# A change to a kernel

A Trainium2 kernel in raw Bass. Each change is traced through the code before it is run; then its result is given, and at the end why.

## The inputs

From the reference program:

~~~python
D_MODEL = 1024
BATCH = 1
SEQ = 1024
DEPTH = 2
CTX_LEN = 256
GRID_W = 64
MIX_W = D_MODEL
FOURIER_W = MIX_W // 4
FOURIER_GROUPS = 4
FOURIER_GD = FOURIER_W // FOURIER_GROUPS
POOL_W = MIX_W // 4
POOL_WINDOWS = (2, 4, 8, 16)
POOL_GD = POOL_W // len(POOL_WINDOWS)
ATTN_W = MIX_W - FOURIER_W - POOL_W
QK_DIM = 64
V_DIM = 2 * QK_DIM
N_HEADS = ATTN_W // V_DIM
QK_W = N_HEADS * 2 * QK_DIM
Q_BLOCK = 128
ROPE_THETA = 10000.0
EPS = 1e-6
A_OFF = 0
B_OFF = A_OFF + FOURIER_W
Q_OFF = B_OFF + POOL_W
K_OFF = Q_OFF + QK_W
V_OFF = K_OFF + QK_W
G_OFF = V_OFF + ATTN_W
IN_W = G_OFF + MIX_W
DEPTH_2 = 1
CHUNK = 64
SUB = 16
N_SUB = CHUNK // SUB
A_HEADS = 8
A_DK = 128
A_KEY = A_HEADS * A_DK
A_DV = D_MODEL // A_HEADS
B_HEADS = 4
B_KEY = D_MODEL // 2
B_DK = B_KEY // B_HEADS
B_DV = D_MODEL // B_HEADS
B_RANK = 16
B_GATE_NORM = 16.0
C_HEADS = 8
C_DK = 128
C_KEY = C_HEADS * C_DK
C_DV = D_MODEL // C_HEADS
C_CONV = 4
C_QKV = 2 * C_KEY + D_MODEL
D_FF = 4 * D_MODEL
def setup_inputs(seed=0):
    out = dict(first_inputs(seed))
    for name, value in second_inputs(seed + 1).items():
        if name != "x":
            out[name + "_2"] = value
    return out
def setup_inputs(seed=0):
    import zlib
    import numpy as np
    out = dict(_drawn_inputs(seed))
    spreads = {}
    factors = {'qk_norm_g': 8.0, 'lam_vecs': 2.81, 'subln_g': 3.789}
    for name, (base, spread) in spreads.items():
        noise = np.random.default_rng([zlib.crc32(name.encode()), seed]).standard_normal(out[name].shape)
        drawn = base * np.exp(spread * noise) if base else spread * noise
        out[name] = jnp.asarray(drawn.astype(out[name].dtype))
    for name, factor in factors.items():
        out[name] = (out[name] * factor).astype(out[name].dtype)
    return out
~~~

## The kernel

This version passes the check below. Parts that the changes do not touch are left out, as marked.

~~~python
from contextlib import ExitStack, contextmanager
import math
import concourse.bass as bass
import concourse.mybir as mybir
F32 = mybir.dt.float32
F32R = mybir.dt.float32r
ALU = mybir.AluOpType
ACT = mybir.ActivationFunctionType
AX = mybir.AxisListType
P = 128
D = 1024
KD = D // P
SEQ, CTX = 1024, 256
NT, NTC = SEQ // P, CTX // P
NTA = NT + NTC
DEPTH = 2
EPS = 1e-6
CH = 512
FW = 256
HEADS, QK, DV = 4, 64, 128
# ... lines 21 to 23 left out
A_HEADS, B_HEADS, C_HEADS = 8, 4, 8
# ... lines 25 to 27 left out
LEVELS = 7
# ... lines 29 to 41 left out
    before = nc.snapshot_sems()
# ... lines 43 to 45 left out
def modulations(C):
    nc, ins = C.nc, C.ins
    NCH = 3 * D // CH
    NB = 4
    N = DEPTH * NCH
    with ExitStack() as st:
        sb = lambda n, s: st.enter_context(nc.sbuf_tensor(f"m_{n}", s, F32))
        sem = lambda n: nc.alloc_semaphore(f"m_{n}")
# ... lines 54 to 63 left out
        ps = st.enter_context(nc.psum_tensor("m_ps", [P, NB, CH], F32))
# ... lines 65 to 72 left out
        s_w = [sem(f"w_loaded{b}") for b in range(NB)]
# ... lines 74 to 83 left out
        def _(sp):
            def load(n):
                l, cols = chunk(n)
# ... lines 87 to 161 left out
        def _(dve):
            def take(n):
                l, cols = chunk(n)
# ... lines 165 to 198 left out
def norm_project(C, tag, x_in, norms, segs, gains=(), next_loads=None):
    nc, ins = C.nc, C.ins
    NB = 8
    SG = 4
    KH = KD // 2
    with ExitStack() as st:
        sb = lambda n, s, dt=F32: st.enter_context(nc.sbuf_tensor(f"{tag}_{n}", s, dt))
        sem = lambda n: nc.alloc_semaphore(f"{tag}_{n}")
        raw = sb("raw", [P, 2, KH, CH])
        wh = sb("wh", [P, 2, KH, CH], F32R)
        wl = sb("wl", [P, 2, KH, CH], F32R)
# ... lines 210 to 212 left out
        sq = sb("sq", [P, D])
        ms = sb("ms", [P, NTA])
        rs = sb("rs", [P, NTA])
        xs = sb("xs", [P, 2, D])
        full = sb("full", [P, 2, KD, P])
        ps = st.enter_context(nc.psum_tensor(f"{tag}_ps", [P, NB, CH], F32))
        pt = ps[:, NB - 2:NB, :].rearrange("p b (k n) -> p (b k) n", n=P)
        s_raw = [sem(f"raw{h}_loaded") for h in range(2)]
        s_wh = [sem(f"hi{h}_ready") for h in range(2)]
        s_wl = [sem(f"lo{h}_ready") for h in range(2)]
# ... lines 223 to 226 left out
        s_st = [sem(f"stored{q}") for q in range(SG)]
# ... lines 228 to 246 left out
            per = len(s["tiles"]) if s["kind"] == "token" else 2 * (CH // P)
# ... lines 248 to 258 left out
        def _(pe):
# ... lines 260 to 265 left out
                            t = s["tiles"][j]
# ... lines 267 to 280 left out
            def first_chunk():
# ... lines 282 to 284 left out
                for j in range(NB - 2):
                    for kh in range(2):
# ... lines 287 to 289 left out
                        if j == 0:
                            pe.wait_ge(s_wl[kh], 1)
# ... lines 292 to 305 left out
            for x, s in enumerate(plan):
                per, group = s["per"], s["group"]
                with pe.Fori(1 if x == 0 else 0, s["steps"]) as i:
                    for b in range(group):
                        c = s["c0"] + group * i + b
                        for kh in range(2):
                            pe.wait_ge(s_wl[kh], c + 1)
# ... lines 313 to 343 left out
        def wait_taken(eng, s, i, u):
            gp = s["group"] * s["per"]
            eng.wait_ge(s_mm, s["n0"] + gp * i + u + 1)
            eng.wait_ge(s_st[u % SG], 16 * (s["n0"] // SG + (gp // SG) * i + u // SG + 1))
        @block.scalar
        def _(act):
            act.sem_inc(s_eA, NB // 2)
            def split(kh, c):
                act.wait_ge(s_raw[kh], 16 * (c + 1))
                act.copy(wh[:, kh], raw[:, kh]).then_inc(s_wh[kh], 1)
# ... lines 354 to 359 left out
            def square(i):
                act.wait_ge(s_xl[i % XB], 16 * (i // XB + 1))
                act.activation(sq[:], xt[:, i % XB, :], ACT.Square, accum_out=ms[:, i:i + 1]).then_inc(s_ms, 1)
                act.drain()
            def shape(i):
# ... lines 365 to 373 left out
                act.copy(part(C.hi, 0, t), full[:, i % 2, 0:KH]).then_inc(s_hA, 1)
# ... lines 375 to 385 left out
        def _(pool):
            def root(i):
                pool.wait_ge(s_ms, i + 1)
                inverse_root(C, pool, rs[:, i:i + 1], ms[:, i:i + 1], D).then_inc(s_rs, 1)
            def rest(i):
                t = normed[i][0]
                pool.wait_ge(s_hA, i + 1)
                pool.tensor_tensor(part(C.lo, 0, t), full[:, i % 2, 0:KH], part(C.hi, 0, t), ALU.subtract).then_inc(s_lA, 1)
# ... lines 394 to 413 left out
        def _(dve):
            dve.sem_inc(s_eD, NB // 2)
            def split(kh, c):
                dve.wait_ge(s_wh[kh], c + 1)
                dve.tensor_tensor(wl[:, kh], raw[:, kh], wh[:, kh], ALU.subtract).then_inc(s_wl[kh], 1)
# ... lines 419 to 421 left out
            def scaled(i):
# ... lines 423 to 425 left out
                dve.tensor_scalar(xs[:, i % 2, :], xt[:, i % XB, :], rs[:, i:i + 1], None, ALU.mult).then_inc(s_xs, 1)
            def shape(i):
# ... lines 428 to 436 left out
                dve.tensor_tensor(part(C.lo, 1, t), full[:, i % 2, KH:], part(C.hi, 1, t), ALU.subtract).then_inc(s_lD, 1)
# ... lines 438 to 452 left out
        def _(sp):
            for q in range(SG):
                sp.sem_inc(s_st[q], 16)
# ... lines 456 to 467 left out
            for on, name in gains:
                sp.dma_start(on[:], ins[name][0].partition_broadcast(P)).then_inc(s_on, 16)
            for kh in range(2):
                sp.wait_ge(s_wl[kh], 1)
# ... lines 472 to 474 left out
            def step(s, i, b, target, chunk):
                c = s["c0"] + s["group"] * i + b
                if target:
                    sp.wait_ge(s_wl[0], c + 2)
                    load(target, 0, chunk)
                for j in range(s["per"]):
# ... lines 481 to 487 left out
                        t = s["tiles"][j]
# ... lines 489 to 492 left out
                    sp.dma_start(dst, stg[:, u % SG, :]).then_inc(s_st[u % SG], 16)
                if target:
                    sp.wait_ge(s_wl[1], c + 2)
                    load(target, 1, chunk)
            for q, s in enumerate(plan):
# ... lines 498 to 500 left out
                for part, a, z in ((0, 0, cut), (1, cut, whole)):
# ... lines 502 to 505 left out
                    if next_loads and (q == 0 or part == 0):
                        for x in range(SG):
                            sp.wait_ge(s_st[x], 16 * ((s["n0"] + z * group * s["per"]) // SG + 1))
# ... lines 509 to 515 left out
            for q in range(SG):
                sp.wait_ge(s_st[q], 16 * (total // SG + 1))
def prepare_space(C, l):
    nc, ins = C.nc, C.ins
    tiles = NT if l == DEPTH - 1 else NTA
    NR = 3
    F = Shared()
    F.NR = NR
    sizes = lambda s: 4 * math.prod(s[1:])
# ... lines 525 to 534 stand in the diff
        sb("kept", [P, kept // 4])
        F.tensors = [sb(n, s) for n, s in own]
        sb("busy", [P, (busy - kept - sum(sizes(s) for n, s in own)) // 4])
        F.tensors += [sb(n, s) for n, s in early]
    ab, dft0, raw, nyq, chan, gq, cg, sg = F.tensors[len(own):]
    sem = lambda n: nc.alloc_semaphore(f"f{l}_{n}")
# ... lines 541 to 545 left out
    def load_dft(sp, g):
        sp.dma_start((dft0, F.tensors[len(own) - 1])[g][:], ins["t_dft_x"][g].rearrange("(k p) n -> p k n", p=P)[:, :, 0:CH]).then_inc(F.s_dft[g], 16)
    F.load_dft = load_dft
    def rows_ab(sp, t0, t1):
        sp.dma_start(ab[:, t0:t1], C.p_dram[t0 * P:t1 * P, 0:2 * FW].rearrange("(t p) n -> p t n", p=P)).then_inc(F.s_ab, 16)
    def first_columns(sp):
# ... lines 552 to 554 left out
        sp.dma_start(gq[:].rearrange("p a b -> p (a b)"),
                     ins["qk_norm_g"][l].rearrange("a b -> (a b)").partition_broadcast(P)).then_inc(F.s_rope, 16)
# ... lines 557 to 563 left out
    def context_rows(sp):
        if tiles > NT:
            rows_ab(sp, NT, tiles)
    F.next_loads = (first_columns, queries_keys, context_rows)
    return F
def prepare(C, l, F):
    nc, ins = C.nc, C.ins
    last = l == DEPTH - 1
    tiles = NT if last else NTA
# ... lines 573 to 581 stand in the diff
        pp = lambda t: ps[:, 2 + t % 2, 0:2 * P].rearrange("p (c n) -> p c n", c=2)
        po = lambda t: ps[:, 2 + at[t] % 2, :]
        pn = lambda c: ps[:, 2 + c, 0:1]
        pr = lambda t: ps[:, t % 2, 0:FW]
# ... lines 586 to 602 left out
        s_p = sem("windows_done")
        s_pc = sem("windows_taken")
        s_o = sem("branch_out")
# ... lines 606 to 611 stand in the diff
        outs = [0, 1, 4, 5, 2, 3, 6, 7] + list(range(NT, tiles))
        at = {t: i for i, t in enumerate(outs)}
        turned = [4, 5, 6, 7]
        def cols(n):
            return (512, 1024) if n >= NT and last else (0, 1024)
        @block.sync
        def _(sp):
            def load_qk(n):
                if n >= NR:
                    sp.wait_ge(s_free, n - NR + 1)
                a, z = cols(n)
# ... lines 623 to 625 left out
            for g in range(4):
                o = QK * (g % 2)
                sp.dma_start(wfb[o:o + QK, g // 2, o:o + QK], ins["w_fourier"][l, g]).then_inc(s_wd, 16)
                sp.dma_start(wpb[o:o + QK, g // 2, o:o + QK], ins["w_pool"][l, g]).then_inc(s_wd, 16)
            sp.dma_start(band[:], ins["t_band"]).then_inc(s_tab, 16)
            sp.dma_start(flip[:], ins["t_flip"]).then_inc(s_tab, 16)
            sp.dma_start(psc[:].rearrange("p a b -> p (a b)"), ins["pool_scale"][l].partition_broadcast(P)).then_inc(s_tab, 16)
            if not last:
                for g in range(2):
# ... lines 635 to 640 stand in the diff
                pe.wait_ge(s_n, n + 1)
                if n >= 2:
                    pe.wait_ge(s_tk, n - 1)
                for c in range(cols(n)[0] // P, 8):
                    mm = pe.transpose(pt(n)[:, c, :], nrm[:, n % 2, c * P:(c + 1) * P], C.ident[:])
                mm.then_inc(s_T, 1)
            def token_dft(d):
# ... lines 648 to 652 left out
                for k in range(NT):
                    mm = pe.matmul(py(d), ab[:, k, c * P:(c + 1) * P], dft[g][:, k, :], start=(k == 0), stop=(k == NT - 1))
# ... lines 655 to 657 left out
            def context_dft(d):
                g, c = d // 2, d % 2
                pe.wait_ge(s_yc, UX + d - 1)
                for k in range(NTC):
                    mm = pe.matmul(py(d)[:, 0:CTX], ab[:, NT + k, c * P:(c + 1) * P], dftc[:, g, k, :], start=(k == 0), stop=(k == NTC - 1))
# ... lines 663 to 685 left out
            def turned_rows(t):
# ... lines 687 to 693 left out
                from_columns(pr(t), lambda g, c: ytx[:, g, c, k:k + P], negated).then_inc(s_r, 1)
            def branch_out(t):
                n = at[t]
                if n < 2:
                    pe.wait_ge(s_pc, tiles)
                else:
                    pe.wait_ge(s_oc, n - 1)
                if t in turned:
                    pe.wait_ge(s_rc, turned.index(t) + 1)
# ... lines 703 to 754 left out
        def _(act):
            def squares(n):
# ... lines 757 to 760 left out
                act.activation(sq[:, n % 2, a:z], raw[:, n % NR, a:z], ACT.Square).then_inc(s_sq, 1)
            def take_qk(n):
# ... lines 763 to 765 left out
                act.copy(C.kT[:, :, n * P:(n + 1) * P], pt(n)[:, 4:8, :]).then_inc(s_tk, 1)
            def take_dft(d):
# ... lines 768 to 771 left out
                act.copy(ytx[:, g, c, 0:CH], py(d)).then_inc(s_yc, 1)
            def take_context_dft(d):
                g, c = d // 2, d % 2
                act.wait_ge(s_y, UX + d + 1)
                act.copy(ytc[:, g, c, :], py(d)[:, 0:CTX]).then_inc(s_yc, 1)
            def take_windows(t):
                act.wait_ge(s_p, t + 1)
                act.copy(mixf[:, t, FW:].rearrange("p (c n) -> p c n", c=2), pp(t)).then_inc(s_pc, 1)
            def take_turned(t):
                act.wait_ge(s_r, turned.index(t) + 1)
                if t >= 6:
                    act.wait_ge(s_o, at[t - 2] + 1)
                act.copy(rev[:, t % 2, :], pr(t)).then_inc(s_rc, 1)
            def take_out(t):
                act.wait_ge(s_o, at[t] + 1)
                act.copy(mixf[:, t, :], po(t)).then_inc(s_oc, 1)
# ... lines 788 to 801 left out
            act.copy(G[:], pg).then_inc(s_gc, 1)
# ... lines 803 to 828 left out
        def _(pool):
            pool.memset(wfb[:], 0.0).then_inc(s_z, 1)
            pool.memset(wpb[:], 0.0).then_inc(s_z, 1)
            def roots(n):
                a, z = cols(n)
                pool.wait_ge(s_ms, n + 1)
                inverse_root(C, pool, rs[:, n % 2, a // QK:z // QK], ss[:, n % 2, a // QK:z // QK], QK).then_inc(s_rs, 1)
            pool.memset(ytx[:, 1, :, CH:CH + 1], 0.0).then_inc(s_z, 1)
# ... lines 837 to 840 left out
            pool.tensor_tensor(wpb[:], wpb[:], psc[:], ALU.mult).then_inc(s_wp, 1)
# ... lines 842 to 844 left out
        def _(dve):
# ... lines 846 to 861 left out
            def normed(n):
# ... lines 863 to 869 left out
                dve.tensor_tensor(out, raw[:, n % NR, a:z].rearrange("p (g n) -> p g n", n=QK),
                                  rs[:, b, a // QK:z // QK].unsqueeze(2).to_broadcast([P, ng, QK]), ALU.mult).then_inc(s_free, 1)
# ... lines 872 to 879 left out
                r = t1[:].rearrange("p (w g a h n) -> p w g a h n", w=2, a=2, h=2, n=16)
# ... lines 881 to 886 left out
                o = nrm[:, b, :].rearrange("p (w g n) -> p w g n", w=2, n=QK)
                dve.tensor_tensor(o, o, cg[:, :, n, :].unsqueeze(2).to_broadcast([P, 2, 8, QK]), ALU.mult)
                dve.drain()
                dve.tensor_tensor(nrm[:, b, :], nrm[:, b, :], t1[:], ALU.add).then_inc(s_n, 1)
# ... lines 891 to 894 left out
            for n in range(NTA):
                normed(n)
                if n + 2 < NTA:
                    sums(n + 2)
def attention_out(C, l, x_in, x_out):
    nc, ins = C.nc, C.ins
    SCALE = QK ** -0.5
    lam_init = 0.8 - 0.6 * math.exp(-0.3 * l)
# ... lines 903 to 912 stand in the diff
        nb = sb("nb", [P, 2, 2])
        sm = sb("sm", [P, 2, 2, 2])
# ... lines 915 to 937 stand in the diff
        s_x = [sem(f"x_loaded{b}") for b in range(2)]
        s_xs = [sem(f"x_stored{b}") for b in range(2)]
        s_v = sem("v_loaded")
# ... lines 941 to 946 left out
        s_t = sem("turned")
        s_tc = sem("turned_taken")
        s_o = sem("pv_done")
        s_oc = sem("pv_taken")
        s_sg = sem("silu_ready")
        s_ms = sem("head_sums")
        s_rs = sem("head_rs")
# ... lines 954 to 959 stand in the diff
        keys = lambda t: (0, NTA) if t < NT else (NT, NTC)
        batches = lambda t: [(i, min(4, keys(t)[1] - i)) for i in range(0, keys(t)[1], 4)]
        ring_T, ring_y, at = [0] * U, [0] * tiles, 0
        for n in range(HEADS * (tiles + 2)):
            t, h = unit(n)
            if h == 2 and 0 <= t - 1 < tiles:
                ring_y[t - 1] = at
                at += 2
            if n < U:
                ring_T[n] = at
                at += len(batches(t))
        def out_piece(t, h):
            return {3: (t - 1, 0, 0), 0: (t - 2, 0, 1), 1: (t - 2, 1, 0), 2: (t - 2, 1, 1)}[h]
        @block.sync
        def _(sp):
# ... lines 975 to 980 stand in the diff
                    sp.wait_ge(s_xs[t % 2], 16 * (t // 2))
                sp.dma_start(xt[:, t % 2, :], x_in(t)).then_inc(s_x[t % 2], 16)
            def store_x(t):
                sp.wait_ge(s_xu, t + 1)
# ... lines 985 to 1000 stand in the diff
                sp.wait_ge(s_xs[b], 16 * (tiles // 2))
        @block.tensor
        def _(pe):
            def scores(n):
# ... lines 1005 to 1009 left out
                pe.matmul(scc(0), lhs(0), rhs(0, SEQ, SEQ + CTX), start=True, stop=True).then_inc(s_c, 1)
# ... lines 1011 to 1016 left out
                pe.matmul(scc(1), lhs(1), rhs(1, SEQ, SEQ + CTX), start=True, stop=True).then_inc(s_s, 1)
            def turn_y(t):
                pe.wait_ge(s_y, t + 1)
                for r in range(2):
                    if r == 0:
                        pe.wait_ge(s_tc, ring_y[t])
                    else:
                        pe.wait_ge(s_oc, min(U, HEADS * (t + 1) + 2))
                    for k in range(4):
                        mm = pe.transpose(tp(r)[:, k * P:(k + 1) * P], y[:, (4 * r + k) * P:(4 * r + k + 1) * P], C.ident[:])
                    mm.then_inc(s_t, 1)
            def turn_probs(n, q):
                t, h = unit(n)
# ... lines 1030 to 1046 stand in the diff
                k0, nk = keys(t)
                pe.wait_ge(s_tc, ring_T[n] + len(batches(t)))
                if n > 0:
                    pe.wait_ge(s_oc, n)
                for k in range(nk):
                    mm = pe.matmul(tp(1)[:, 0:P], pT[:, k, :], C.v_sb[:, k0 + k, h * DV:(h + 1) * DV],
                                   start=(k == 0), stop=(k == nk - 1))
                mm.then_inc(s_o, 1)
            def product(t, half, part):
                if part == 0:
# ... lines 1057 to 1068 stand in the diff
            for n in range(HEADS * (tiles + 2)):
                t, h = unit(n)
                if n + 1 < U:
                    scores(n + 1)
                if h == 2 and t - 1 < tiles and t >= 1:
# ... lines 1074 to 1078 left out
                if 0 <= to < tiles:
# ... lines 1080 to 1083 left out
        def _(act):
            def exps(n):
# ... lines 1086 to 1089 left out
                for m in range(2):
                    act.wait_ge(s_m, 2 * n + m + 1)
                    if t < NT:
                        act.activation(pr[:, b, m, 0:SEQ], scx(m), ACT.Exp, bias=nb[:, b, m:m + 1], scale=SCALE,
                                       accum_out=sm[:, b, 0, m:m + 1])
                    act.activation(pr[:, b, m, SEQ:SEQ + CTX], scc(m), ACT.Exp, bias=nb[:, b, m:m + 1], scale=SCALE,
                                   accum_out=sm[:, b, 1, m:m + 1]).then_inc(s_e, 1)
            def take_probs(n, q):
                first, count = batches(unit(n)[0])[q]
                act.wait_ge(s_t, ring_T[n] + q + 1)
                act.copy(pT[:, first:first + count, :].rearrange("p a b -> p (a b)"), tp(q % 2)[:, 0:count * P]).then_inc(s_tc, 1)
            def take_y(t):
                for r in range(2):
# ... lines 1103 to 1115 stand in the diff
                    for q in range(len(batches(t))):
                        take_probs(n, q)
                if n + 1 < U:
                    exps(n + 1)
                if h == 0 and 1 <= t <= tiles:
                    silu(t - 1)
        @block.gpsimd
        def _(pool):
            for t in range(tiles):
                pool.wait_ge(s_ms, t + 1)
                inverse_root(C, pool, rs[:, t % 2, :], ms[:, t % 2, :], DV).then_inc(s_rs, 1)
        @block.vector
        def _(dve):
# ... lines 1129 to 1148 left out
            def combine(n):
                t, h = unit(n)
                b = n % 2
                k0, nk = keys(t)
                dve.wait_ge(s_e, 2 * n + 2)
                sums = sm[:, b, 1, :]
                if t < NT:
                    sums = ri[:, b, 4:6]
                    dve.tensor_tensor(sums, sm[:, b, 0, :], sm[:, b, 1, :], ALU.add)
                    dve.drain()
                dve.reciprocal(ri[:, b, 0:2], sums)
                dve.drain()
# ... lines 1161 to 1167 stand in the diff
                dve.wait_ge(s_o, n + 1)
                dve.tensor_scalar(oa[:, t % 2, h * DV:(h + 1) * DV], tp(1)[:, 0:P], ri[:, n % 2, 0:1], None, ALU.mult).then_inc(s_oc, 1)
            def sums(t):
                dve.drain()
# ... lines 1172 to 1183 stand in the diff
                dve.wait_ge(s_rs, t + 1)
                for h in range(HEADS):
                    c = slice(2 * FW + h * DV, 2 * FW + (h + 1) * DV)
                    e = dve.scalar_tensor_tensor(y[:, c], oa[:, b, h * DV:(h + 1) * DV], rs[:, b, h:h + 1], g[:, b, c],
                                                 ALU.mult, ALU.mult)
                e.then_inc(s_y, 1)
# ... lines 1190 to 1198 stand in the diff
                e = dve.tensor_tensor(xt[:, b, c], xt[:, b, c], up[:], ALU.add)
# ... lines 1200 to 1210 stand in the diff
                    sums(t - 1)
                if h == 1 and 1 <= t <= tiles:
                    gated(t - 1)
# ... lines 1214 to 1219 stand in the diff
B_Q, B_K, B_V, B_GK, B_G = 4096, 4608, 5120, 6144, 6160
C_QKV, C_A, C_G, MERGE, N_IN = 7184, 10256, 10272, 11296, 14368
RANK = 16
T_AQ, T_AF, T_BQ, T_BK, T_C = 0, 1024, 2048, 2560, 3072
N_AI, N_AG, N_BV, N_BG, N_CG, N_M = 0, 1024, 2048, 3072, 4096, 5120
def small_projections(C):
    nc, ins = C.nc, C.ins
    BH = B_HEADS
    with ExitStack() as st:
        sb = lambda n, s: st.enter_context(nc.sbuf_tensor(f"s_{n}", s, F32))
        sem = lambda n: nc.alloc_semaphore(f"s_{n}")
        low = sb("low", [2 * RANK, SEQ])
        pl = st.enter_context(nc.psum_tensor("s_pl", [P, 2, CH], F32))
        pc = st.enter_context(nc.psum_tensor("s_pc", [P, NT, 2 * RANK], F32))
        pg = st.enter_context(nc.psum_tensor("s_pg", [P, 4, CH], F32))
# ... lines 1235 to 1240 left out
        block = st.enter_context(nc.Block())
# ... lines 1242 to 1280 left out
def gated_linear(C):
    nc, ins = C.nc, C.ins
    H = A_HEADS + B_HEADS
    VA, VB = D // A_HEADS, D // B_HEADS
# ... lines 1285 to 1290 left out
    first = lambda n: n < A_HEADS
# ... lines 1292 to 1295 left out
    for n, _, _ in parts:
        x_made.append(x_made[-1] + (L2 - 1 if first(n) else L2))
    with ExitStack() as st:
        sb = lambda n, s: st.enter_context(nc.sbuf_tensor(f"g_{n}", s, F32))
        sem = lambda n: nc.alloc_semaphore(f"g_{n}")
# ... lines 1301 to 1313 left out
        S = sb("S", [P, 2, VB])
        o = C.normed
        sq = sb("sq", [P, 2, VB])
        ss = sb("ss", [P, 2, NCK])
        rs = sb("rs", [P, 2, NCK])
        pa = st.enter_context(nc.psum_tensor("g_pa", [P, 2, LEVELS + 1, CK], F32))
        pk = st.enter_context(nc.psum_tensor("g_pk", [P, CH], F32))
        po = st.enter_context(nc.psum_tensor("g_po", [P, 2, CH], F32))
# ... lines 1322 to 1338 left out
        s_oc = sem("o_taken")
# ... lines 1340 to 1343 left out
        s_st = [sem(f"head_stored{b}") for b in range(2)]
        block = st.enter_context(nc.Block())
        at = lambda m: (m // NCK, m % NCK)
        upd = lambda m: UPD * (m // NCK) + m % NCK
        @block.sync
        def _(sp):
# ... lines 1350 to 1363 left out
            def store(n):
# ... lines 1365 to 1367 left out
                sp.dma_start(o_dram[:, j * dv:(j + 1) * dv].rearrange("(c p) n -> p c n", p=P),
                             o[:, n % 2, :, 0:dv]).then_inc(s_st[n % 2], 16)
# ... lines 1370 to 1391 left out
            for b in range(2):
                sp.wait_ge(s_st[b], 16 * (H // 2))
        @block.scalar
        def _(act):
# ... lines 1396 to 1422 left out
            def take_k(m):
                act.wait_ge(s_kT, upd(m) + 1)
                act.copy(kd[:, m % 2], pk[:, 0:CK]).then_inc(s_kc, 1)
# ... lines 1426 to 1440 left out
            for m in range(M):
# ... lines 1442 to 1445 left out
                if c == 0 and n >= 2:
                    act.wait_ge(s_st[n % 2], 16 * (n // 2))
                dv = width(n)
                act.activation(sq[:, m % 2, 0:dv], po[:, m % 2, 0:dv], ACT.Square, accum_out=ss[:, n % 2, c:c + 1])
                act.copy(o[:, n % 2, c, 0:dv], po[:, m % 2, 0:dv]).then_inc(s_oc, 1)
# ... lines 1451 to 1462 left out
        def _(dve):
# ... lines 1464 to 1466 left out
            def prepare(p, s):
# ... lines 1468 to 1470 left out
                keys = bk[:, b, t] if first(n) else bb[:, b, t]
# ... lines 1472 to 1478 left out
                elif s == 0:
# ... lines 1480 to 1482 left out
                    if first(n):
                        dve.tensor_tensor(keys, bb[:, b, t], k[:, b, t], ALU.subtract).then_inc(s_kz, 1)
                        dve.drain()
                elif s == 1:
                    dve.tensor_tensor(by_chunk(X[:, b, LEVELS + 1, t]),
                                      by_chunk(bb[:, b, t])[:, :, CK - 1:CK].to_broadcast([P, c1 - c0, CK]),
                                      by_chunk(keys), ALU.subtract).then_inc(s_sub, 1)
                else:
# ... lines 1491 to 1494 left out
                    dve.tensor_tensor(dst[:, :, 1, :], src[:, :, 1, :], mid, ALU.subtract).then_inc(s_sub, 1)
# ... lines 1496 to 1596 left out
def gated_delta(C):
    nc, ins = C.nc, C.ins
    H = C_HEADS
    NL = 2 * (LEVELS - 1)
    with ExitStack() as st:
        sb = lambda n, s: st.enter_context(nc.sbuf_tensor(f"d_{n}", s, F32))
        sem = lambda n: nc.alloc_semaphore(f"d_{n}")
# ... lines 1604 to 1606 left out
        turned = sb("turned", [P, LEVELS + 1, CK])
# ... lines 1608 to 1619 left out
        ss = sb("ss", [P, 2, NCK])
        rs = sb("rs", [P, 2, NCK])
# ... lines 1622 to 1636 left out
        S = sb("S", [P, 2, CK])
# ... lines 1638 to 1641 left out
        sq = cv[:, 0:2, :].rearrange("p q (c t) -> p q c t", t=CK)
        ps = st.enter_context(nc.psum_tensor("d_ps", [P, 8, CH], F32))
# ... lines 1644 to 1650 left out
        s_st = [sem(f"head_stored{b}") for b in range(2)]
# ... lines 1652 to 1815 left out
                pool.tensor_scalar(rs[:, 0], rs[:, 0], float(P) ** -0.5, None, ALU.mult).then_inc(s["rs"], 1)
# ... lines 1817 to 2122 left out
def closing(C, out):
    nc, ins = C.nc, C.ins
# ... lines 2125 to 2128 left out
    KH = KD // 2
# ... lines 2130 to 2132 left out
    with ExitStack() as st:
        sbk = lambda k, n, s, dt=F32: k.enter_context(nc.sbuf_tensor(f"z_{n}", s, dt))
        sem = lambda n: nc.alloc_semaphore(f"z_{n}")
        hi = sbk(st, "hi", [P, KD, CH], F32R)
        lo = sbk(st, "lo", [P, KD, CH], F32R)
        with ExitStack() as sy:
            ogm = sbk(sy, "ogm", [P, 2, 3, NJ, D])
            y = sbk(sy, "y", [P, 2, D])
            yT = sbk(sy, "yT", [P, 2, KD, P])
# ... lines 2142 to 2145 left out
        wh = sbk(st, "wh", [P, 2, KH * CH], F32R)
        wl = sbk(st, "wl", [P, 2, KH * CH], F32R)
# ... lines 2148 to 2159 left out
        turned = uT[:, 8:16, :]
        ps = st.enter_context(nc.psum_tensor("z_ps", [P, 8, CH], F32))
        blocks = lambda a: ps[:, a:a + 2, :].rearrange("p a (k n) -> p (a k) n", n=P)
        pt, pn = blocks(0), (blocks(2), blocks(6))
        po = lambda t: ps[:, 4 + 2 * (t % 2):6 + 2 * (t % 2), :]
# ... lines 2165 to 2189 left out
        s_wh = [sem(f"weights_hi{b}") for b in range(2)]
        s_wl = [sem(f"weights_lo{b}") for b in range(2)]
        s_half = sem("first_half_chunk_used")
        s_up = sem("up_done")
# ... lines 2194 to 2203 left out
        s_out = sem("rows_stored")
# ... lines 2205 to 2270 left out
        def _(pe):
# ... lines 2272 to 2298 left out
            def up(half, c):
                for kh in range(2):
                    pe.wait_ge(s_wl[kh], NW * half + c + 1)
                    for i in range(TT):
# ... lines 2303 to 2311 left out
                        for k in range(KH):
                            cols = slice(k * CH + i * P, k * CH + (i + 1) * P)
# ... lines 2314 to 2320 left out
            def down_tile(f, t, h):
                b, k = f % 4 // 2, f % 2
                cols, rows = slice(k * D + h * CH, k * D + (h + 1) * CH), slice(t * P, (t + 1) * P)
# ... lines 2324 to 2376 left out
        def _(act):
# ... lines 2378 to 2405 left out
            def weights(b, n):
# ... lines 2407 to 2410 left out
                elif m < UC:
                    act.wait_ge((s_half, s_up)[b], (UC * half + m + 1, Q * half + TT * (m + 1))[b])
# ... lines 2413 to 2416 left out
                act.copy(wh[:, b], raw(b, n)).then_inc(s_wh[b], 1)
            def take(half, q):
                n = Q * half + q
                act.wait_ge(s_up, n + 1)
# ... lines 2421 to 2423 left out
            def hidden(half, f):
# ... lines 2425 to 2429 left out
                act.copy(uh[:, f % 2], uT[:, f, :]).then_inc(s_uh, 1)
            def second_half(q):
                act.wait_ge(s_n1, 16)
                act.copy(hi[:, 2 * q:2 * q + 2, :], turned[:, 2 * q:2 * q + 2, :]).then_inc(s_h1, 1)
# ... lines 2434 to 2492 left out
        def _(dve):
# ... lines 2494 to 2508 left out
            def tail_y(t):
                dve.wait_ge(s_ss, t + 1)
                dve.drain()
                dve.scalar_tensor_tensor(mo[:], flat(po(t)), ms2[:, t % 2, 1:2], ypost[:], ALU.mult, ALU.mult).then_inc(s_mo, 1)
# ... lines 2513 to 2522 left out
            def weights(b, n):
                dve.wait_ge(s_wh[b], n + 1)
                dve.tensor_tensor(wl[:, b], raw(b, n), wh[:, b], ALU.subtract).then_inc(s_wl[b], 1)
# ... lines 2526 to 2528 left out
            def hidden(half, f):
                dve.wait_ge(s_uh, FT * half + f + 1)
                dve.tensor_tensor(ul[:, f % 2], uT[:, f, :], uh[:, f % 2], ALU.subtract).then_inc(s_ul, 1)
            def second_half(q):
                dve.wait_ge(s_h1, q + 1)
                two = slice(2 * q, 2 * q + 2)
                dve.tensor_tensor(lo[:, two, :], turned[:, two, :], hi[:, two, :], ALU.subtract).then_inc(s_l1, 1)
# ... lines 2536 to 2577 left out
def second_block(C, out, x_in):
    nc, ins = C.nc, C.ins
    C.pt_dram = nc.dram_tensor("pt_dram", (T_C + 3 * D, SEQ), F32, kind="Internal").ap()
    C.pn_dram = nc.dram_tensor("pn_dram", (SEQ, N_M + 3 * D), F32, kind="Internal").ap()
    C.o_dram = [nc.dram_tensor(f"o{b}_dram", (SEQ, D), F32, kind="Internal").ap() for b in "abc"]
    with ExitStack() as s2:
        sb = lambda n, shape, dt=F32, k=s2: k.enter_context(nc.sbuf_tensor(n, shape, dt))
        spare = sb("spare", [P, KD * D])
        C.gk = spare[:, 0:B_HEADS * SEQ].rearrange("p (h t) -> p h t", h=B_HEADS)
        C.normed = spare[:, B_HEADS * SEQ:].rearrange("p (b c n) -> p b c n", b=2, c=NCK)
        C.relu = spare[:, KD * CH:KD * CH + 2 * CH].rearrange("p (b n) -> p b n", b=2)
        C.w_out = spare[:].rearrange("p (k n) -> p k n", k=KD)
        C.raw = spare[:, 0:KD * CH].rearrange("p (b n) -> p b n", b=2)
        C.ab = sb("ab2", [P, NT, 2 * C_HEADS])
        at = KD * CH + 2 * CH
        C.post, C.xs2 = spare[:, at:at + D], spare[:, at + D:at + 2 * D]
        C.full = spare[:, at + 2 * D:at + 3 * D].rearrange("p (k n) -> p k n", k=KD)
        C.turned_dram = nc.dram_tensor("turned_dram", (P, KD, CH), F32, kind="Internal").ap()
        with fresh_semaphores(nc):
            with ExitStack() as s3:
                C.hi = s3.enter_context(nc.sbuf_tensor("him", [P, KD, SEQ], F32R))
                C.lo = s3.enter_context(nc.sbuf_tensor("lom", [P, KD, SEQ], F32R))
# ... lines 2600 to 2618 left out
def tables():
# ... lines 2620 to 2634 left out
    band = np.zeros((P, 5, 4, P))
# ... lines 2636 to 2642 left out
        for kind, (r, c) in enumerate(((0, 0), (1, 1), (3, 3), (0, 1), (1, 0))):
# ... lines 2644 to 2646 left out
    half = QK // 2
# ... lines 2648 to 2665 left out
def build(nc, ins, out):
    C = Shared()
    C.nc, C.ins = nc, ins
    C.x_dram = [nc.dram_tensor(f"x{l}_dram", (SEQ + CTX, D), F32, kind="Internal").ap() for l in range(DEPTH)]
# ... lines 2670 to 2674 left out
    C.p_dram = nc.dram_tensor("p_dram", (SEQ + CTX, INW), F32, kind="Internal").ap()
    with ExitStack() as st:
        sb = lambda n, s, k=st: k.enter_context(nc.sbuf_tensor(n, s, F32))
        C.ident = sb("ident", [P, P])
        C.minus_half = sb("minus_half", [P, 16])
        C.n_eps = sb("n_eps", [P, len(NORMED), 16])
        C.ones = sb("ones", [P, P])
        C.shifts = [sb(f"shift{l}", [P, 2, KD]) for l in range(DEPTH)]
        C.scales = [sb(f"scale{l}", [P, 2, KD]) for l in range(DEPTH)]
        C.neglams = [sb(f"neglam{l}", [P, 16])[:, 0:1] for l in range(DEPTH)]
        C.zero_shift = sb("zero_shift", [P, 2, KD])
        C.mix_scale = sb("mix_scale", [P, 2, KD])
        C.mlp_scale = sb("mlp_scale", [P, 2, KD])
        C.bg = sb("bg", [P, 16])
# ... lines 2689 to 2694 stand in the diff
        for l in range(DEPTH):
            last = l == DEPTH - 1
            C.shift, C.scale, C.neglam = C.shifts[l], C.scales[l], C.neglams[l]
            with fresh_semaphores(nc):
                space = prepare_space(C, l)
                with ExitStack() as s2:
                    C.hi = s2.enter_context(nc.sbuf_tensor(f"hi{l}", [P, KD, SEQ + CTX], F32R))
                    C.lo = s2.enter_context(nc.sbuf_tensor(f"lo{l}", [P, KD, SEQ + CTX], F32R))
                    w = ins["w_in"][l]
                    c = slice(K0, G0) if last else slice(0, INW)
                    norm_project(C, f"p{l}", x_of[l], [(0, NT, 0), (NT, NTC, 1)], [
# ... lines 2706 to 2712 stand in the diff
                    C.v_sb = sb(f"v{l}", [P, NTA, 512], s1)
                    attention_out(C, l, x_of[l], x_of[l + 1])
        second_block(C, out, x_of[DEPTH])
_INS = ["x", "c", "ctx", "c_ctx", "norm_g", "w_mod", "b_mod", "w_in", "w_fourier", "w_pool", "pool_scale",
        "qk_norm_g", "lam_vecs", "subln_g", "w_out", "ln_mix_pre_2", "ln_mix_post_2", "ln_mlp_pre_2",
# ... lines 2718 to 2720 left out
def kernel(**inputs):
# ... lines 2722 to 2727 left out
    ins = {n: nc.dram_tensor(n, a.shape, F32, kind="ExternalInput").ap() for n, a in arrays.items()}
    out = nc.dram_tensor("out", (1, SEQ, D), F32, kind="ExternalOutput").ap()
# ... lines 2730 to 2732 left out
~~~

## The check

Each version is built for the chip and then run in the instruction-level simulator with its race detector on. The run must end, and the outputs must be finite and agree with the reference within bounds. A version can fail by a data race, a semaphore race, a deadlock, NaN or inf, wrong values, a read of memory that it has not written, or a refusal by the build. The simulator fills memory that was never written with NaN and refuses most reads of bytes that still belong to an earlier tile.

## Change 1, to the kernel above

~~~diff
--- before.py
+++ after.py
@@ -525,10 +525,10 @@
     own = [("flip", [P, P]), ("G1n", [P, 2, P]), ("ytx", [P, 2, 2, CH + 8]), ("rev", [P, 2, FW]), ("dftc", [P, 2, NTC, CTX]),
            ("band", [P, 5, 4, P]), ("wfb", [P, 2, P]), ("wpb", [P, 2, P]), ("psc", [P, 2, P]), ("G", [P, 2, 2, P]),
            ("ytc", [P, 2, 2, CTX]), ("sq", [P, 2, 2 * 512]), ("ss", [P, 2, 16]), ("rs", [P, 2, 16]), ("nrm", [P, 2, 2 * 512]),
-           ("t1", [P, 2 * 512]), ("dft1", [P, NT, CH])]
+           ("t1", [P, 2 * 512]), ("mixf", [P, tiles, 2 * FW]), ("dft1", [P, NT, CH])]
     early = [("ab", [P, tiles, 2 * FW]), ("dft0", [P, NT, CH]), ("raw", [P, NR, 2 * 512]), ("nyq", [P, 8]), ("chan", [P, 2, P]),
              ("gq", [P, 2, QK]), ("cg", [P, 2, NT, QK]), ("sg", [P, 2, NT, QK])]
-    kept = 4 * (NTA * 2 * FW + 2 * HEADS * (SEQ + CTX))
+    kept = 4 * (2 * HEADS * (SEQ + CTX))
     busy = 4 * (2 * KD * (SEQ + CTX) + 3 * KD * CH + 4 * CH)
     with ExitStack() as st:
         sb = lambda n, s: st.enter_context(nc.sbuf_tensor(f"f{l}_{n}", s, F32))
@@ -573,9 +573,9 @@
     NR = F.NR
     with ExitStack() as st:
         sem = lambda n: nc.alloc_semaphore(f"f{l}_{n}")
-        (flip, G1n, ytx, rev, dftc, band, wfb, wpb, psc, G, ytc, sq, ss, rs, nrm, t1, dft1,
+        (flip, G1n, ytx, rev, dftc, band, wfb, wpb, psc, G, ytc, sq, ss, rs, nrm, t1, mixf, dft1,
          ab, dft0, raw, nyq, chan, gq, cg, sg) = F.tensors
-        dft, mixf = (dft0, dft1), C.mixf
+        dft = (dft0, dft1)
         ps = st.enter_context(nc.psum_tensor(f"f{l}_ps", [P, 8, CH], F32))
         py = lambda d: ps[:, d % 2, :]
         pg = ps[:, 2, :].rearrange("p (g c n) -> p g c n", g=2, c=2)
@@ -606,6 +606,7 @@
         s_oc = sem("branch_out_taken")
         s_r = sem("turned_rows")
         s_rc = sem("turned_rows_taken")
+        s_st = sem("rows_stored")
         block = st.enter_context(nc.Block())
         UX, UC = 4, 0 if last else 4
         HALF = NT // 2
@@ -635,6 +636,10 @@
                     sp.dma_start(dftc[:, g], ins["t_dft_c"][g].rearrange("(k p) n -> p k n", p=P)).then_inc(s_dftc, 16)
             for n in range(3, NTA):
                 load_qk(n)
+            for t in outs:
+                sp.wait_ge(s_oc, at[t] + 1)
+                sp.dma_start(C.mix_dram[t * P:(t + 1) * P, :], mixf[:, t, :]).then_inc(s_st, 16)
+            sp.wait_ge(s_st, 16 * tiles)
         @block.tensor
         def _(pe):
             def turn(n):
@@ -903,10 +908,13 @@
     tiles = NT if l == DEPTH - 1 else NTA
     U = HEADS * tiles
     with ExitStack() as st:
-        sb = lambda n, s: st.enter_context(nc.sbuf_tensor(f"a{l}_{n}", s, F32))
+        sb = lambda n, s, dt=F32: st.enter_context(nc.sbuf_tensor(f"a{l}_{n}", s, dt))
         sem = lambda n: nc.alloc_semaphore(f"a{l}_{n}")
+        wh = sb("wh", [P, KD, D], F32R)
+        wl = sb("wl", [P, KD, D], F32R)
+        yTh = sb("yTh", [P, 2, KD, P], F32R)
+        yTl = sb("yTl", [P, 2, KD, P], F32R)
         pr = sb("pr", [P, 2, 2, SEQ + CTX])
-        df = sb("df", [P, SEQ + CTX])
         pT = sb("pT", [P, NTA, P])
         mc = sb("mc", [P, 2, 2])
         mx = sb("mx", [P, 2, 2])
@@ -915,23 +923,25 @@
         ri = sb("ri", [P, 2, 6])
         ms_ = sb("minus_scale", [P, 1])
         oa = sb("oa", [P, 2, HEADS * DV])
-        w = sb("w", [P, KD, D])
         g = sb("g", [P, 2, D])
-        sq = sb("sq", [P, HEADS * DV])
+        mix = sb("mix", [P, 2, 2 * FW])
         ms = sb("ms", [P, 2, HEADS])
         rs = sb("rs", [P, 2, HEADS])
         sub = sb("sub", [P, DV])
         y = sb("y", [P, D])
-        yT = sb("yT", [P, 2, KD, P])
         up = sb("up", [P, CH])
+        sq = up
         xt = sb("xt", [P, 2, D])
-        gate = sb("gate", [P, 2, D])
+        gate = sb("gate", [P, D])
         ps = st.enter_context(nc.psum_tensor(f"a{l}_ps", [P, 8, CH], F32))
         scx = lambda m: ps[:, 2 * m:2 * m + 2, :].rearrange("p a b -> p (a b)")
         scc = lambda m: ps[:, 4, m * CTX:(m + 1) * CTX]
         tp = lambda r: ps[:, 5 + r, :]
         po = ps[:, 7, :]
-        s_w = sem("w_loaded")
+        s_w = [sem(f"w_loaded{b}") for b in range(2)]
+        s_wh = sem("w_hi_ready")
+        s_wl = sem("w_lo_ready")
+        s_mix = [sem(f"branches_loaded{b}") for b in range(2)]
         s_sub = sem("subln_loaded")
         s_gate = sem("mod_gates_loaded")
         s_g = [sem(f"gate_loaded{b}") for b in range(2)]
@@ -954,6 +964,7 @@
         s_y = sem("y_ready")
         s_po = sem("half_product_done")
         s_up = sem("half_product_taken")
+        s_yl = sem("turned_y_split")
         s_xu = sem("x_updated")
         block = st.enter_context(nc.Block())
         unit = lambda n: (n // HEADS, n % HEADS)
@@ -975,6 +986,9 @@
             def load(t):
                 if t >= 2:
                     sp.wait_ge(s_y, t - 1)
+                else:
+                    sp.wait_ge(s_wl, KD - 1 + t)
+                sp.dma_start(mix[:, t % 2, :], C.mix_dram[t * P:(t + 1) * P, :]).then_inc(s_mix[t % 2], 16)
                 sp.dma_start(g[:, t % 2, :], C.p_dram[t * P:(t + 1) * P, G0:INW]).then_inc(s_g[t % 2], 16)
             def load_x(t):
                 if t >= 2:
@@ -985,16 +999,20 @@
                 sp.dma_start(x_out(t), xt[:, t % 2, :]).then_inc(s_xs[t % 2], 16)
             sp.dma_start(C.v_sb[:], C.p_dram[:, V0:G0].rearrange("(t p) n -> p t n", p=P)).then_inc(s_v, 16)
             sp.dma_start(sub[:], ins["subln_g"][l].partition_broadcast(P)).then_inc(s_sub, 16)
+            for k in range(KD):
+                if k >= 2:
+                    sp.wait_ge(s_wl, k - 1)
+                sp.dma_start(g[:, k % 2, :], ins["w_out"][l][k * P:(k + 1) * P, :]).then_inc(s_w[k % 2], 16)
             for t in range(2):
                 load(t)
                 load_x(t)
-            sp.dma_start(w[:], ins["w_out"][l].rearrange("(k p) n -> p k n", p=P)).then_inc(s_w, 16)
-            for r in range(2):
-                sp.dma_start(gate[:, r, :], C.gate_dram[l][r].partition_broadcast(P)).then_inc(s_gate, 16)
+            sp.dma_start(gate[:], C.gate_dram[l][0].partition_broadcast(P)).then_inc(s_gate, 16)
             for t in range(tiles):
                 if t + 2 < tiles:
                     load(t + 2)
                 store_x(t)
+                if t == NT - 1 and tiles > NT:
+                    sp.dma_start(gate[:], C.gate_dram[l][1].partition_broadcast(P)).then_inc(s_gate, 16)
                 if t + 2 < tiles:
                     load_x(t + 2)
             for b in range(2):
@@ -1030,17 +1048,22 @@
                 if q == 0 and n == 0:
                     pe.wait_ge(s_v, 16)
                 first, count = batches(t)[q]
+                k0 = keys(t)[0]
                 turned = h == 2 and t >= 1
                 if q == 0:
                     pe.wait_ge(s_d, n + 1)
-                    if n > 0:
-                        pe.wait_ge(s_tc, ring_T[n] - 1 if turned else ring_T[n])
-                if q == 1 and n > 0:
-                    pe.wait_ge(s_tc if turned else s_oc, ring_T[n] if turned else n)
+                    if turned:
+                        pe.wait_ge(s_yl, 2 * (t - 1) + 1)
+                    elif n > 0:
+                        pe.wait_ge(s_tc, ring_T[n])
+                if q == 1 and turned:
+                    pe.wait_ge(s_yl, 2 * (t - 1) + 2)
+                elif q == 1 and n > 0:
+                    pe.wait_ge(s_oc, n)
                 if q == 2:
                     pe.wait_ge(s_tc, ring_T[n] + 1)
                 for k in range(count):
-                    mm = pe.transpose(tp(q % 2)[:, k * P:(k + 1) * P], df[:, (first + k) * P:(first + k + 1) * P], C.ident[:])
+                    mm = pe.transpose(tp(q % 2)[:, k * P:(k + 1) * P], pr[:, n % 2, 0, (k0 + first + k) * P:(k0 + first + k + 1) * P], C.ident[:])
                 mm.then_inc(s_t, 1)
             def values(n):
                 t, h = unit(n)
@@ -1057,12 +1080,13 @@
                     if 2 * t + half > 0:
                         pe.wait_ge(s_up, 2 * t + half)
                     if half == 0:
-                        pe.wait_ge(s_tc, ring_y[t] + 2)
+                        pe.wait_ge(s_yl, 2 * t + 2)
                         if t == 0:
-                            pe.wait_ge(s_w, 16)
+                            pe.wait_ge(s_wl, KD)
+                cols = slice(half * CH, (half + 1) * CH)
                 for k in range(4 * part, 4 * part + 4):
-                    mm = pe.matmul(po, yT[:, t % 2, k, :], w[:, k, half * CH:(half + 1) * CH],
-                                   start=(k == 0), stop=(k == KD - 1))
+                    for q, (y_, w_) in enumerate(((yTh, wh), (yTh, wl), (yTl, wh))):
+                        mm = pe.matmul(po, y_[:, t % 2, k, :], w_[:, k, cols], start=(k == 0 and q == 0), stop=(k == KD - 1 and q == 2))
                 if part == 1:
                     mm.then_inc(s_po, 1)
             scores(0)
@@ -1103,13 +1127,19 @@
                     act.wait_ge(s_t, ring_y[t] + r + 1)
                     if t >= 2 and r == 0:
                         act.wait_ge(s_po, 2 * (t - 1))
-                    act.copy(yT[:, t % 2, 4 * r:4 * r + 4, :].rearrange("p a b -> p (a b)"), tp(r)).then_inc(s_tc, 1)
+                    act.copy(yTh[:, t % 2, 4 * r:4 * r + 4, :].rearrange("p a b -> p (a b)"), tp(r)).then_inc(s_tc, 1)
             def silu(t):
                 act.wait_ge(s_g[t % 2], 16 * (t // 2 + 1))
                 act.activation(g[:, t % 2, :], g[:, t % 2, :], ACT.Silu).then_inc(s_sg, 1)
+            def round_w(k):
+                act.wait_ge(s_w[k % 2], 16 * (k // 2 + 1))
+                act.copy(wh[:, k, :], g[:, k % 2, :]).then_inc(s_wh, 1)
             exps(0)
             for n in range(HEADS * (tiles + 2)):
                 t, h = unit(n)
+                if n < KD // 2:
+                    for k in (2 * n, 2 * n + 1):
+                        round_w(k)
                 if h == 2 and 1 <= t <= tiles:
                     take_y(t - 1)
                 if n < U:
@@ -1161,7 +1191,7 @@
                 dve.scalar_tensor_tensor(ri[:, b, 2:3], ri[:, b, 1:2], sums[:, 0:1], C.neglam[:], ALU.mult, ALU.mult)
                 dve.drain()
                 z = slice(k0 * P, (k0 + nk) * P)
-                dve.scalar_tensor_tensor(df[:, 0:nk * P], pr[:, b, 1, z], ri[:, b, 2:3], pr[:, b, 0, z],
+                dve.scalar_tensor_tensor(pr[:, b, 0, z], pr[:, b, 1, z], ri[:, b, 2:3], pr[:, b, 0, z],
                                          ALU.mult, ALU.add).then_inc(s_d, 1)
             def take(n):
                 t, h = unit(n)
@@ -1172,12 +1202,14 @@
                 dve.tensor_tensor(sq[:], oa[:, t % 2], oa[:, t % 2], ALU.mult)
                 dve.drain()
                 dve.tensor_reduce(ms[:, t % 2, :], sq[:].rearrange("p (h n) -> p h n", h=HEADS), AX.X, ALU.add).then_inc(s_ms, 1)
+                dve.drain()
             def gated(t):
                 b = t % 2
                 dve.wait_ge(s_sg, t + 1)
                 if t > 0:
                     dve.wait_ge(s_t, ring_y[t - 1] + 2)
-                dve.tensor_tensor(y[:, 0:2 * FW], C.mixf[:, t, :], g[:, b, 0:2 * FW], ALU.mult)
+                dve.wait_ge(s_mix[b], 16 * (t // 2 + 1))
+                dve.tensor_tensor(y[:, 0:2 * FW], mix[:, b, :], g[:, b, 0:2 * FW], ALU.mult)
                 s = g[:, b, 2 * FW:D].rearrange("p (h n) -> p h n", h=HEADS)
                 dve.tensor_tensor(s, s, sub[:].unsqueeze(1).to_broadcast([P, HEADS, DV]), ALU.mult)
                 dve.drain()
@@ -1190,9 +1222,9 @@
             def update(t, half):
                 b, c = t % 2, slice(half * CH, (half + 1) * CH)
                 dve.wait_ge(s_po, 2 * t + half + 1)
-                if t == 0 and half == 0:
-                    dve.wait_ge(s_gate, 32)
-                dve.tensor_tensor(up[:], po, gate[:, 0 if t < NT else 1, c], ALU.mult).then_inc(s_up, 1)
+                if t in (0, NT) and half == 0:
+                    dve.wait_ge(s_gate, 16 * (t // NT + 1))
+                dve.tensor_tensor(up[:], po, gate[:, c], ALU.mult).then_inc(s_up, 1)
                 dve.drain()
                 if half == 0:
                     dve.wait_ge(s_x[b], 16 * (t // 2 + 1))
@@ -1200,11 +1232,21 @@
                 if half == 1:
                     e.then_inc(s_xu, 1)
                 dve.drain()
+            def split_w(k):
+                dve.wait_ge(s_wh, k + 1)
+                dve.tensor_tensor(wl[:, k, :], g[:, k % 2, :], wh[:, k, :], ALU.subtract).then_inc(s_wl, 1)
+            def split_y(t):
+                for r in range(2):
+                    dve.wait_ge(s_tc, ring_y[t] + r + 1)
+                    two = (slice(None), t % 2, slice(4 * r, 4 * r + 4))
+                    dve.tensor_tensor(yTl[two], tp(r).rearrange("p (a b) -> p a b", b=P), yTh[two], ALU.subtract).then_inc(s_yl, 1)
             maxima(0)
             for n in range(HEADS * (tiles + 2)):
                 t, h = unit(n)
                 if n < U:
                     combine(n)
+                if h == 2 and 1 <= t <= tiles:
+                    split_y(t - 1)
                 if n + 1 < U:
                     maxima(n + 1)
                 if h == 0 and 1 <= t <= tiles:
@@ -1214,6 +1256,9 @@
                 to, half, part = out_piece(t, h)
                 if part == 1 and 0 <= to < tiles:
                     update(to, half)
+                if n < KD // 2:
+                    for k in (2 * n, 2 * n + 1):
+                        split_w(k)
                 if n < U:
                     take(n)
 A_Q, A_F, A_I, A_G = 0, 1024, 2048, 3072
@@ -2689,6 +2734,7 @@
         C.wg = sb("wg", [RANK, B_HEADS * P])
         C.narrow_hi = st.enter_context(nc.sbuf_tensor("narrow_hi", [P, KD, 2 * RANK], F32R))
         C.narrow_lo = st.enter_context(nc.sbuf_tensor("narrow_lo", [P, KD, 2 * RANK], F32R))
+        C.mix_dram = nc.dram_tensor("mix_dram", (SEQ + CTX, 2 * FW), F32, kind="Internal").ap()
         C.gate_dram = [nc.dram_tensor(f"gate{l}_dram", (2, D), F32, kind="Internal").ap() for l in range(DEPTH)]
         with fresh_semaphores(nc):
             modulations(C)
@@ -2706,7 +2752,6 @@
                                          dict(w=w, out=C.p_dram, kind="token", tiles=range(NT)),
                                          dict(w=w[:, c], out=C.p_dram[:, c], kind="token", tiles=range(NT, NTA))], next_loads=space.next_loads)
                 with ExitStack() as s1:
-                    C.mixf = sb(f"mixf{l}", [P, NTA, 2 * FW], s1)
                     C.qT = sb(f"qT{l}", [P, HEADS, SEQ + CTX], s1)
                     C.kT = sb(f"kT{l}", [P, HEADS, SEQ + CTX], s1)
                     prepare(C, l, space)
~~~

### Trace

1. The diff, hunk by hunk.
- `prepare_space`: `mixf` [P, tiles, 512] joins `own` before `dft1`, and `kept` drops to qT plus kT.
- `prepare`: unpacks `mixf`, adds `s_st`, and sp stores each `mixf` row block to `C.mix_dram`.
- `attention_out` buffers: F32R `wh`, `wl`, `yTh`, `yTl` are added. `df`, `w`, `yT` go, `sq` becomes `up`, `gate` halves, `mix` is new, and `s_w` is split in two beside new `s_wh`, `s_wl`, `s_mix`, `s_yl`.
- sp: weights stream through `g`, `mix` is loaded, and gate row 1 is loaded after tile 7.
- pe: `turn_probs` reads `pr` and waits on `s_yl`. `product` does three matmuls per k.
- act: `take_y` writes `yTh`, and `round_w` is added.
- dve: `combine` works in place, and `split_w` and `split_y` (which reads banks 5 and 6) are added.
- `build`: `mix_dram` is added and `C.mixf` goes.

2. Does the `prepare_space` layout still hold? `busy` = 4*(20480+12288+2048) = 139264 bytes. `kept` = 40960. In floats `own` is 14048 + 5120 + 4096 = 23264, or 93056 bytes. The pad is 5248 bytes, positive, so the early tensors keep their address. qT plus kT take 2*4*1280*4 = 40960 bytes, equal to `kept`. `F.tensors[len(own) - 1]` is still `dft1`, and the unpack order matches.

3. Are the rows in `mix_dram` complete? sp waits `s_oc >= at[t] + 1` before storing `mixf[:, t, :]`, which is what `take_out(t)` increments after its full 512-column copy. The closing `s_st >= 16 * tiles` is a total over all stores, so shared counting cannot pass early. For the last layer only rows 0 to 1023 are stored and loaded.

4. SBUF in `attention_out`, in floats: wh+wl 16384, yTh+yTl 4096, pr 5120, pT 1280, small ones 33, oa 1024, g 2048, mix 1024, ms+rs 16, sub 128, y 1024, up 512, xt 2048, gate 1024. That is 35761, or 143044 bytes. qT, kT and v add 61440, giving 204484. The outer tensors are 5824 bytes plus 64 per `NORMED` entry (its length is left out). For four entries the total is 210564, against about 208 KiB usable per the Trainium skill's SBUF page. About 2 KB remains, enough for small padding.

5. Weight streaming. Chunks 0 and 1 load at once; chunk k waits `s_wl >= k - 1`, meaning chunk k-2 was split, which itself followed `round_w(k-2)`. At n=0 act rounds 0 and 1, and dve splits them before `take(0)`. At n=1 act needs chunks 2 and 3, released by `s_wl` 1 and 2 from dve step 0, whose `combine(0)` and `maxima(1)` need only `exps(0)` and `scores(1)`. At n=3 chunks 6 and 7 finish. `load(0)` waits 7 and `load(1)` waits 8, exactly the last user of each slot. The first `silu` is at n=4 and the first product at n=7. No cycle appears.

6. `gate`: row 1 is issued after `store_x(7)`, which waits `s_xu >= 8`, past the last read of row 0. `update(8, 0)` waits 16*(8//8+1) = 32, and `update(0, 0)` waits 16. Closed. `mix` slot t%2 is refilled after `s_y >= t - 1`, which follows the gated read of tile t-2.

7. `sq = up`: both are used only by dve. `update` ends in a drain, and `sums` has drains around its write and after its reduce, so the overlap is ordered.

8. In-place `pr[:, b, 0, z]`: can `exps(n + 2)` overwrite it while PE transposes unit n? Act issues `exps(n + 2)` at step n+1, after `take_probs(n, q)` at step n waited for every `s_t` of unit n. PE reads after `s_d >= n + 1`. For context tiles k0=8, and the added `k0` selects columns 1024 to 1279, the same as `z`. This holds.

9. F32R operands: act and dve write rounded tensors, and each matmul pairs F32R with F32R into the 512-column fp32 bank 7, as do the existing projections. `yTl[t%2]` is overwritten only after `take_y(t)` waited `s_po >= 2*(t-1)`. `product` waits `s_yl >= 2*t + 2`. Good.

10. Banks 5 and 6 now have a second reader of turned y: `split_y` reads `tp(r)` after `s_tc`. Who protects each read? For t=1..7 there are three batches. q=0 waits `s_yl >= 2*(t-1)+1` before writing bank 5, and q=1 waits `2*(t-1)+2` before writing bank 6. Ordered.

11. Middle layer case, t=8, h=2, n=34 (layer 0, tiles=10). `keys(8)` = (8, 2), so `batches(8)` = [(0, 2)]: only q=0 exists, and the q==1 wait never runs. PE turns y(7) into banks 5 and 6. `turn_probs(34, 0)` waits `s_yl >= 15`, i.e. only r=0 of `split_y(7)`, and writes bank 5. Next in bank 6 comes `values(34)`, writing `tp(1)[:, 0:P]`.

12. What does `values(34)` wait for? `s_tc >= ring_T[34] + 1` comes from act copying the one probability batch; that follows act's own reads of y, but says nothing of dve's r=1 read. `s_oc >= 34` comes from `take(33)`, which dve issues before `split_y(7)` in step 34. Could anything else order it? At h=2 the piece is (6, 1, 1), and `product` waits only when `part == 0`. `scores(35)` precedes `turn_y`. `s_d >= 35` comes from `combine(34)`, also before `split_y`. The PE call lines are left out, but every helper's waits relevant here are printed, and none needs `s_yl >= 16`.

13. So dve's read of `tp(1)` for r=1 (waiting only `s_tc >= ring_y[7] + 2`) and PE's write to bank 6 are unordered. The same pattern recurs at n=38 with t=9. Before the change bank 6's y had only act as reader, and the `s_tc` count covered it. The Trainium skill's PSUM page says a TensorE write and a VectorE read of one bank and quadrant must be kept apart by a semaphore. The usual timing may put the read first, since act's copy and twelve product matmuls intervene, but that is no ordering.

14. Weighing: layout, weight streaming and buffer reuse hold. Space is tight but appears to fit. The missing order on bank 6 at context tiles is real on the printed lines, and a race detector that tracks ordering should report it in layer 0. The forecast is a data race between `split_y(7)` r=1 and `values(34)`.

Verdict before the run: it fails with a data race (chance of passing: 12 in 100).

### Result

The version failed with a data race.

~~~text
PsumBankConflict: PSUM bank conflict (core 0): PE WRITE(a0_ps) and the earlier DVE READ(a0_ps) both use PSUM bank 6, partitions 0-31, and nothing orders them: the earlier instruction is DVE instruction #688 and engine PE is only synchronized with DVE instructions through #687.
Prior Instruction I-6083 : DVE TensorTensor wait:S[a0_turned_taken]>=114 out=[dt.float32r@a0_yTl_set+1536:[[2048, 128], [1, 512]]] in=[dt.float32@a0_ps_set+3072:[[4096, 128], [1, 512]], dt.float32r@a0_yTh_set+1536:[[2048, 128], [1, 512]]] op=AluOpType.subtract  update:S[a0_turned_y_split]++1
Current Instruction I-4302 :  PE Matmult wait:S[a0_pv_taken]>=34 out=[dt.float32@a0_ps_set+3072:[[4096, 128], [1, 128]]] in=[dt.float32@v0_set+4352:[[5120, 128], [1, 128]], dt.float32@a0_pT_set:[[1280, 128], [1, 128]]] start_tensor_calc=True stop_tensor_calc=False tile_size=(128, 128) tile_position=(0, 0) 
~~~

## Trying a fix

Steps 11 to 13 found it: DVE #688, waiting `a0_turned_taken` at 114, is `split_y(7)` with r=1, and the PE matmul waiting `a0_pv_taken` at 34 is `values(34)`, both in bank 6. `values` must wait for the second `s_yl` increment; that also covers n=38.

~~~diff
--- before.py
+++ after.py
@@ -1070,4 +1070,6 @@
                 k0, nk = keys(t)
                 pe.wait_ge(s_tc, ring_T[n] + len(batches(t)))
+                if h == 2 and t >= 1:
+                    pe.wait_ge(s_yl, 2 * t)
                 if n > 0:
                     pe.wait_ge(s_oc, n)
~~~

At n=34 and n=38 the new waits ask `s_yl` for 16 and 18, both increments of `split_y(7)` and `split_y(8)`, before bank 6 is written. Those splits need `turn_y` and `take_y`, which precede the probability copies, so no cycle appears. For t below 8 the q=1 wait already asks as much. No space is added. The remaining risk is a later fault that this one hid, or wrong values from the split product. Chance of passing: 84 in 100.

The patched version passed the check.

The run confirms that the added wait removes the reported fault and that nothing else in the check fails; the patched version was not run on a chip. The patch cures the fault. For t below 8 its wait repeats the one at q=1. At t=8 and t=9 it holds `values` for a read that must end first. The forecast's order of `turn_y` rests on left-out PE call lines.

## Why change 1 failed

The deciding rule comes from the Trainium skill's PSUM page: a TensorE write and a VectorE read of one bank and quadrant need a semaphore between them. Before the change act alone read the turned y, and `s_tc` covered it. The page records collision errors and wrong reads, so a chip is exposed whenever the two overlap. That was not run.

The trace in hindsight. The forecast was right. Steps 11 and 12 decided it, and both hold: they name the reader, the writer, the bank and the missing q=1 wait. The recount gives, for layer 0, 93056 bytes for `own` and a 5248-byte pad, and 143044 bytes in `attention_out`. In the last layer `mixf` has eight tiles, so `own` is 4096 bytes smaller and the pad as much larger.

Step 12 leaned on the unprinted PE call lines for the order of the helpers, and step 13's remark on timing did too; the message confirms the missing order. Step 4 assumed four `NORMED` entries; the failing version was built and the patched version passed, so space is settled. The pass also settles the weight streaming, `gate` reload and in-place `pr` doubts for the checker.

To carry over. When a change adds a second engine as reader of a PSUM ring slot, check that the next write to that bank and quadrant is ordered after the new read, by a wait of its own or through another instruction that is already ordered so. Check the shorter iterations too, where the batch that carries the wait may not exist.
